# A change to a kernel

A Trainium2 kernel in Tile. Each change is traced through the code before it is run; then its result is given, and at the end why.

## The inputs

From the reference program:

~~~python
D_MODEL = 2048
BATCH = 1
SEQ = 512
DEPTH = 2
DEC_BATCH = 8
DEC_SEQ = 1
PAST_LEN = 2048
PAGE_SIZE = 128
ATT_WIDTH = D_MODEL // 2
RWKV_WIDTH = D_MODEL - ATT_WIDTH
HEAD_DIM = 64
N_Q_HEADS = ATT_WIDTH // HEAD_DIM
N_KV_HEADS = 4
GQA_GROUP = N_Q_HEADS // N_KV_HEADS
KV_WIDTH = N_KV_HEADS * HEAD_DIM
WINDOW = 128
BLOCK = WINDOW
ROT_DIM = HEAD_DIM // 4
ROPE_THETA = 500000.0
RW_HEAD = 64
RW_HEADS = RWKV_WIDTH // RW_HEAD
DECAY_LORA = 64
ICLR_LORA = 64
NORM_EPS = 1e-5
GN_EPS = 64e-5
NEG_BIG = -1e30
Q_OFF = 0
KA_OFF = Q_OFF + ATT_WIDTH
VA_OFF = KA_OFF + KV_WIDTH
R_OFF = VA_OFF + KV_WIDTH
KR_OFF = R_OFF + RWKV_WIDTH
VR_OFF = KR_OFF + RWKV_WIDTH
WD_OFF = VR_OFF + RWKV_WIDTH
AD_OFF = WD_OFF + DECAY_LORA
GA_OFF = AD_OFF + ICLR_LORA
GR_OFF = GA_OFF + ATT_WIDTH
IN_WIDTH = GR_OFF + RWKV_WIDTH
SHIFT_DIM = GA_OFF - R_OFF
kernel_name = "hymba_swa_sink_rwkv7_adaln_step"
_drawn_inputs = setup_inputs
def setup_inputs(seed: int = 0) -> dict:
    key = jax.random.key(seed)
    ks = jax.random.split(key, 25)
    f32 = jnp.float32
    def nrm(k, shape, s):
        return jax.random.normal(k, shape, f32) * s
    return {
        "x_prompt": nrm(ks[0], (BATCH, SEQ, D_MODEL), 1.0),
        "x_sample": nrm(ks[1], (DEC_BATCH, DEC_SEQ, D_MODEL), 1.0),
        "cache_k": nrm(ks[2], (DEPTH, DEC_BATCH, WINDOW, N_KV_HEADS, HEAD_DIM), 1.0),
        "cache_v": nrm(ks[3], (DEPTH, DEC_BATCH, WINDOW, N_KV_HEADS, HEAD_DIM), 1.0),
        "state_wkv": nrm(ks[4], (DEPTH, DEC_BATCH, RW_HEADS, RW_HEAD, RW_HEAD), 1.0),
        "state_shift": nrm(ks[5], (DEPTH, DEC_BATCH, SHIFT_DIM), 1.0),
        "c_prompt": nrm(ks[6], (BATCH, D_MODEL), 1.0),
        "c_sample": nrm(ks[7], (DEC_BATCH, D_MODEL), 1.0),
        "norm_g": 1.0 + nrm(ks[8], (DEPTH, D_MODEL), 0.01),
        "w_ada": nrm(ks[9], (DEPTH, D_MODEL, 3 * D_MODEL), 0.5 * D_MODEL ** -0.5),
        "b_ada": nrm(ks[10], (DEPTH, 3 * D_MODEL), 0.01),
        "w_in": nrm(ks[11], (DEPTH, D_MODEL, IN_WIDTH), D_MODEL ** -0.5),
        "mu_shift": jax.random.uniform(ks[12], (DEPTH, SHIFT_DIM), f32),
        "w0": nrm(ks[13], (DEPTH, RWKV_WIDTH), 0.5),
        "w_decay": nrm(ks[14], (DEPTH, DECAY_LORA, RWKV_WIDTH), 0.1),
        "a0": nrm(ks[15], (DEPTH, RWKV_WIDTH), 0.1),
        "w_iclr": nrm(ks[16], (DEPTH, ICLR_LORA, RWKV_WIDTH), 0.1),
        "k_k": 1.0 + nrm(ks[17], (DEPTH, RWKV_WIDTH), 0.1),
        "k_a": 1.0 + nrm(ks[18], (DEPTH, RWKV_WIDTH), 0.1),
        "r_k": nrm(ks[19], (DEPTH, RW_HEADS, RW_HEAD), 0.1),
        "ln_w": 1.0 + nrm(ks[20], (DEPTH, RWKV_WIDTH), 0.1),
        "ln_b": nrm(ks[21], (DEPTH, RWKV_WIDTH), 0.01),
        "sinks": nrm(ks[22], (DEPTH, N_Q_HEADS), 0.5),
        "w_out": nrm(ks[23], (DEPTH, D_MODEL, D_MODEL), D_MODEL ** -0.5),
        "final_g": 1.0 + nrm(ks[24], (D_MODEL,), 0.01),
    }
def setup_inputs(seed=0):
    import zlib
    import numpy as np
    out = dict(_drawn_inputs(seed))
    spreads = {}
    factors = {'norm_g': 4.019, 'ln_w': 2.931, 'ln_b': 21.444, 'sinks': 30.631, 'final_g': 31.186}
    for name, (base, spread) in spreads.items():
        noise = np.random.default_rng([zlib.crc32(name.encode()), seed]).standard_normal(out[name].shape)
        drawn = base * np.exp(spread * noise) if base else spread * noise
        out[name] = __import__('jax').numpy.asarray(drawn.astype(out[name].dtype))
    for name, factor in factors.items():
        out[name] = (out[name] * factor).astype(out[name].dtype)
    return out
~~~

## The kernel

This version passes the check below. Parts that the changes do not touch are left out, as marked.

~~~python
from contextlib import ExitStack
import numpy as np
import concourse.bass as bass
import concourse.tile as tile
from concourse import mybir
from concourse._compat import with_exitstack
F32 = mybir.dt.float32
F32R = mybir.dt.float32r
AF = mybir.ActivationFunctionType
ALU = mybir.AluOpType
AX = mybir.AxisListType
PSUM = bass.MemoryType.PSUM
DRAM = bass.MemoryType.DRAM
L = 2
D = 2048
KT = 16
T = 512
B = 8
N = T + B
NH = N // 2
SHT = 25
EPS = 1e-5
GN_EPS = 64e-5
NW2 = 66
RAWS = 6
DEC = float(np.exp(-0.5))
T_LORA = 0
T_R, T_KR, T_VR = 1, 2, 3
T_K = 25
T_V = 27
T_Q = 29
T_GR = 37
T_GA = 45
NT = 53
P_MU = 0
P_KK = 25
P_KA = 33
P_RK = 41
P_W0 = 49
P_A0 = 57
P_LNW = 65
P_LNB = 73
P_NG = 81
P_BADA = 97
P_SINK = 145
P_SINKS = 161
NP = 162
C_ID = 0
C_BONES = 128
C_CMAT = 256
C_ROT = 384
C_ONES = 512
C_WM = 640
C_AM = 768
C_SEL = 1024
C_ID64 = 1152
C_ZM = 1216
C_RST = 1224
C_RC = C_RST + N
C_RS = C_RC + N
C_IDX = C_RS + N
NC = C_IDX + 256
KO = [8, 9, 10, 11, 12, 13, 0, 1, 2, 3, 4, 5, 6, 7, 14, 15]
QS = [(P, m) for P in range(2) for m in range(4)]
def _order():
    o = [("L",)]
    for p in range(8):
        o += [("P", p, i) for i in range(3)]
        if p >= 2:
            o.append(("R", p - 2))
    o += [("K", 0), ("V", 0), ("K", 1), ("V", 1)]
    o += [("Q",) + q for q in QS]
    o += [("R", 6), ("R", 7)]
    o += [("A", i) for i in range(8)]
    return o
ORDER = _order()
SIDE = 2
DIST = 8
ADA = 60
class Side:
    def __init__(self):
        self.active = []
        self.count = 0
        self.last = 0
    def add(self, gen):
        self.active.append([self.count, gen])
    def run(self, item):
        try:
            w = next(item[1])
        except StopIteration:
            self.active.remove(item)
            return
        item[0] = self.count + (w or DIST)
    def tick(self):
        self.count += 1
        if self.count - self.last < SIDE or not self.active:
            return
        item = min(self.active, key=lambda x: x[0])
        if item[0] <= self.count:
            self.last = self.count
            self.run(item)
    def drain(self, until=None):
        while self.active and not (until and until()):
            item = min(self.active, key=lambda x: x[0])
            self.count = max(self.count, item[0])
            self.run(item)
@with_exitstack
def body(ctx, tc, xt, ct, consts, pars, wada, win, wout, lora, sst, swkv, ck, cv, cvn, fing,
# ... lines 109 to 111 left out
    cpool = ctx.enter_context(tc.tile_pool(name="const", bufs=1))
    wp = ctx.enter_context(tc.tile_pool(name="wp", bufs=4))
    lay = ctx.enter_context(tc.tile_pool(name="lay", bufs=1))
    wk = ctx.enter_context(tc.tile_pool(name="wk", bufs=1))
    sm = ctx.enter_context(tc.tile_pool(name="sm", bufs=4))
    accp = ctx.enter_context(tc.tile_pool(name="accp", bufs=2, space=PSUM))
    psp = ctx.enter_context(tc.tile_pool(name="psp", bufs=4, space=PSUM))
    dp = ctx.enter_context(tc.tile_pool(name="dp", bufs=2, space=DRAM))
    ctx.enter_context(tc.manual_schedule())
    side = Side()
    def t2(shape, name, dt=F32):
        return wk.tile(shape, dt, tag="t2", name=name, bufs=NW2)
    def ps1(name):
        return psp.tile([128, 512], F32, tag="ps", name=name)
    def v2(ap):
        return ap.rearrange("p (a b) -> p a b", a=2)
    cs = t2([128, KT * 32], "cs")
    sy.dma_start(out=cs.rearrange("p (k r) -> p k r", r=32), in_=ct)
    cst = cpool.tile([128, NC], F32, name="cst")
    par = cpool.tile([128, L, NP], F32, name="par")
    fg = cpool.tile([128, KT], F32, name="fg")
# ... lines 133 to 149 left out
    cT = cpool.tile([128, KT, 32], F32, name="cT")
# ... lines 151 to 153 left out
    ve.tensor_scalar(out=cT, in0=ch.rearrange("p (k r) -> p k r", r=32), scalar1=0.5, scalar2=None,
                     op0=ALU.mult)
    bia = cpool.tile([128, 1], F32, name="bia")
    ve.memset(bia, 64 * GN_EPS)
    mhalf = cpool.tile([128, 8], F32, name="mhalf")
    ve.memset(mhalf, -0.5)
    omu = cpool.tile([128, L, SHT], F32, name="omu")
    ve.tensor_scalar(out=omu, in0=par[:, :, P_MU:P_MU + SHT], scalar1=-1.0, scalar2=1.0,
                     op0=ALU.mult, op1=ALU.add)
    hwa = cpool.tile([128, L, 16], F32, name="hwa")
    ve.tensor_scalar(out=hwa, in0=par[:, :, P_W0:P_W0 + 16], scalar1=0.5, scalar2=None, op0=ALU.mult)
    hka = cpool.tile([128, L, 8], F32, name="hka")
    ve.tensor_scalar(out=hka, in0=par[:, :, P_KA:P_KA + 8], scalar1=0.5, scalar2=None, op0=ALU.mult)
    oka = cpool.tile([128, L, 8], F32, name="oka")
    ve.tensor_scalar(out=oka, in0=hka, scalar1=-1.0, scalar2=1.0, op0=ALU.mult, op1=ALU.add)
    lnw8 = cpool.tile([128, L, 8], F32, name="lnw8")
    ve.tensor_scalar(out=lnw8, in0=par[:, :, P_LNW:P_LNW + 8], scalar1=8.0, scalar2=None, op0=ALU.mult)
    nsk = cpool.tile([128, L, 17], F32, name="nsk")
    ve.tensor_scalar(out=nsk, in0=par[:, :, P_SINK:P_SINK + 17], scalar1=-1.0, scalar2=None, op0=ALU.mult)
    mbd = [[cpool.tile([128, 128], F32, name=f"mbd{i}{j}") for j in range(2)] for i in range(2)]
    for i in range(2):
        for j in range(2):
            ge.memset(mbd[i][j], 0.0)
    mods = [lay.tile([128, 3, KT, 9], F32, tag="mod", name=f"mod{l}", bufs=2) for l in range(L)]
    x1 = dp.tile([128, KT, N], F32, tag="x1", name="x1", bufs=1)
    yd = dp.tile([L, 128, 8, N], F32, tag="yd", name="yd", bufs=1)
    def ada(l, blocks, w, ahead):
        mod = mods[l]
        jobs = [(n, k) for n in blocks for k in range(KT)]
        raws = {}
        def load(i):
            if i < len(jobs):
                n, k = jobs[i]
                raws[i] = [t2([128, 512], "rawa") for _ in range(w // 128)]
                for j, raw in enumerate(raws[i]):
                    c = 4 * w * n + 512 * j
                    sy.dma_start(out=raw, in_=wada[l, k * 128:(k + 1) * 128, c:c + 512])
        for i in range(ahead):
            load(i)
        yield ADA
        for i, (n, k) in enumerate(jobs):
            if k == 0:
                ap = ps1("adps")
            raw = raws.pop(i)
            for g in range(4):
                pe.matmul(ap[32 * g:32 * g + 32, 0:w], cT[:, k, :],
                          raw[g] if w == 512 else raw[0][:, 128 * g:128 * g + 128],
                          start=(k == 0), stop=(k == KT - 1))
            load(i + ahead)
            if k < KT - 1:
                yield ADA
                continue
            asb = t2([128, 512], "asb")
            se.copy(out=asb[:, 0:w], in_=ap[:, 0:w])
            yield
            q = n * w // 512
            tp = ps1("adT")
            for j in range(w // 128):
                pe.transpose(tp[:, 128 * j:128 * j + 128], asb[:, 128 * j:128 * j + 128], ident)
            for j in range(w // 128):
                ts = slice(j, 16, 4) if w == 512 else slice(4 * (n % 4), 4 * (n % 4) + 4)
                m = mod[:, q, ts]
                bada = par[:, l, P_BADA + 16 * q:P_BADA + 16 * q + 16]
                ve.tensor_tensor(
                    out=m, in0=tp[:, 128 * j:128 * j + 128].rearrange("p (g r) -> p g r", r=32)[:, :, 0:9],
                    in1=bada[:, ts].unsqueeze(2).to_broadcast([128, 4, 9]), op=ALU.add)
                if q == 1:
                    ve.tensor_scalar(out=m, in0=m, scalar1=1.0, scalar2=None, op0=ALU.add)
                    ve.tensor_tensor(out=m, in0=m, in1=par[:, l, P_NG:P_NG + 16][:, ts].unsqueeze(2)
                                     .to_broadcast([128, 4, 9]), op=ALU.mult)
            yield
    number = {"L": lambda: T_LORA, "P": lambda p, i: 1 + 3 * p + i, "K": lambda i: T_K + i, "V": lambda i: T_V + i,
              "Q": lambda P, m: T_Q + 4 * P + m, "R": lambda i: T_GR + i, "A": lambda i: T_GA + i}
    tiles = [number[it[0]](*it[1:]) for it in ORDER]
    wsrc = [src for l in range(L) for src in [win[l, t] for t in tiles] + [wout[l, t] for t in range(KT)]]
    wseq = []
    for b in range(0, len(wsrc), NT + KT):
# ... lines 231 to 234 left out
    def load_w(n):
        if n < len(wseq):
            i, q = wseq[n]
            raws[n] = wp.tile([128, 4, 128], F32, tag="raw", name="raw", bufs=RAWS)
            sy.dma_start(out=raws[n], in_=wsrc[i][:, 4 * q:4 * q + 4, :])
    def split_w(n, hold=False):
        if n < len(wseq):
            raw = raws.pop(n)
            hi = wp.tile([128, 4, 128], F32R, tag="hi", name="hi")
            lo = wp.tile([128, 4, 128], F32R, tag="lo", name="lo")
            se.copy(out=hi, in_=raw)
            ve.tensor_tensor(out=lo, in0=raw, in1=hi, op=ALU.subtract)
            splits[wseq[n]] = (n, hi, lo)
            if hold:
                later.append(n + RAWS)
            else:
                load_w(n + RAWS)
    def acc_tile(name):
        return accp.tile([128, 2, 512], F32, tag="acc", name=name)
    def quarter(ps, i, q, hh, hl, hold=False):
        n, hi, lo = splits.pop((i, q))
        for k in range(4 * q, 4 * q + 4):
            for j, (a, b) in enumerate(((hi, hh[k]), (hi, hl[k]), (lo, hh[k]))):
                for h in range(2):
                    pe.matmul(ps[:, h, 0:NH], a[:, k % 4], b[:, h * NH:(h + 1) * NH],
                              start=(k == 0 and j == 0), stop=(k == KT - 1 and j == 2))
                    if not (k == KT - 1 and j == 2):
                        side.tick()
        split_w(n + 4, hold)
    def gemm(i, hh, hl, name):
        ps = acc_tile(name)
        for q in range(4):
            quarter(ps, i, q, hh, hl)
        return ps[:, :, 0:NH]
    def mm520(lhsT, rhs, name):
        r = []
        for h in range(2):
            p = ps1(name)
            pe.matmul(p[:, 0:NH], lhsT, rhs[:, h * NH:(h + 1) * NH], start=True, stop=True)
            r.append(p[:, 0:NH])
        return r
    def sumsq(k, x, acc):
        sq = t2([128, N], "sq")
        se.activation(out=sq, in_=x, func=AF.Square)
        if k == 0:
            ve.tensor_copy(acc, sq)
        else:
            ve.tensor_tensor(out=acc, in0=acc, in1=sq, op=ALU.add)
    def rms(acc):
        ps = ps1("rms")
        for n in range(4):
            pe.matmul(ps[:, n:n + 1], acc[:, 128 * n:128 * n + 128], ones[:, 0:1], start=True, stop=True)
        pe.matmul(ps[0:B, 4:5], acc[:, T:N], ones[:, 0:1], start=True, stop=True)
        v = sm.tile([128, 8], F32, tag="rmsv", name="rmsv", bufs=2)
        ve.memset(v, 1.0)
        ve.tensor_scalar(out=v[:, 0:4], in0=ps[:, 0:4], scalar1=1.0 / D, scalar2=EPS, op0=ALU.mult, op1=ALU.add)
        ve.tensor_scalar(out=v[0:B, 4:5], in0=ps[0:B, 4:5], scalar1=1.0 / D, scalar2=EPS, op0=ALU.mult,
                         op1=ALU.add)
        r = sm.tile([128, 8], F32, tag="rmsr", name="rmsr", bufs=2)
        ge.tensor_tensor(out=r[:, 0:5], in0=v[:, 0:5], in1=mhalf[:, 0:5], op=ALU.pow)
        rstd = t2([128, N], "rstd")
        for g in range(2):
            pb = ps1("rmsb")
            for n in range(2):
                pe.matmul(pb[:, 128 * n:128 * n + 128], r[:, 2 * g + n:2 * g + n + 1].to_broadcast([128, 128]), ident,
                          start=True, stop=True)
            if g:
                pe.matmul(pb[:, 256:256 + B], r[0:B, 4:5].to_broadcast([B, 128]), ident[0:B, 0:B], start=True,
                          stop=True)
            w = 256 + (B if g else 0)
            if g:
                se.copy(out=rstd[:, 256:256 + w], in_=pb[:, 0:w])
            else:
                ve.tensor_copy(rstd[:, 0:w], pb[:, 0:w])
        return rstd
    def norm(l, rstd, xb, xs, ks, hh, hl):
        mod = mods[l]
        sl = slice(ks[0], ks[-1] + 1)
        xk = xs[:, sl]
        ve.tensor_tensor(out=xk, in0=xk, in1=rstd[:, T:N].unsqueeze(1).to_broadcast([128, len(ks), B]), op=ALU.mult)
        ve.tensor_tensor(out=xk, in0=xk, in1=mod[:, 1, sl, 1:9], op=ALU.mult)
        ve.tensor_tensor(out=xk, in0=xk, in1=mod[:, 0, sl, 1:9], op=ALU.add)
        xns = {}
        def scaled(k):
            xns[k] = t2([128, T], "xn")
            ve.scalar_tensor_tensor(out=xns[k], in0=xb[k][:, 0:T], scalar=mod[:, 1, k, 0:1], in1=rstd[:, 0:T],
                                    op0=ALU.mult, op1=ALU.mult)
        scaled(ks[0])
        for k in ks:
            xn = xns.pop(k)
            a = t2([128, N], "hh", F32R)
            b = t2([128, N], "hl", F32R)
            se.activation(out=a[:, 0:T], in_=xn, func=AF.Identity, bias=mod[:, 0, k, 0:1])
            se.copy(out=a[:, T:N], in_=xs[:, k])
            if k < ks[-1]:
                scaled(k + 1)
            ve.scalar_tensor_tensor(out=b[:, 0:T], in0=xn, scalar=mod[:, 0, k, 0:1], in1=a[:, 0:T],
                                    op0=ALU.add, op1=ALU.subtract)
            ve.tensor_tensor(out=b[:, T:N], in0=xs[:, k], in1=a[:, T:N], op=ALU.subtract)
            hh.append(a)
            hl.append(b)
    def layer(l, base, hh, hl, xprev, xnext, started=()):
        mod = mods[l]
        sstl = lay.tile([128, SHT, B], F32, tag="sst", name="sstl", bufs=1)
        sy.dma_start(out=sstl, in_=sst[l])
        stash = lay.tile([128, SHT, 9], F32, tag="stash", name="stash", bufs=1)
        dl = lay.tile([128, N], F32, tag="dl", name="dl")
        ysa = lay.tile([128, 8, B], F32, tag="ysa", name="ysa")
        yb = {}
        yo = {}
        def shifted(ps, j, name):
            prev = t2([128, 528], "prev")
            ve.memset(prev[:, 0:1], 0.0)
            se.copy(out=v2(prev[:, 1:N + 1]), in_=ps)
            ve.tensor_copy(stash[:, j, :], ps[:, 1, NH - 9:NH])
            m = t2([128, N], name)
            se.activation(out=v2(m), in_=ps, func=AF.Identity, scale=omu[:, l, j:j + 1])
            ve.tensor_copy(prev[:, T:N], sstl[:, j, :])
            ve.scalar_tensor_tensor(out=m, in0=prev[:, 0:N], scalar=par[:, l, P_MU + j:P_MU + j + 1], in1=m,
                                    op0=ALU.mult, op1=ALU.add)
            return m
        def lora_in(ps):
            dm = shifted(ps, 24, "dm")
            se.activation(out=dl[0:64], in_=dm[0:64], func=AF.Tanh)
            se.copy(out=dl[64:128], in_=dm[64:128])
        def chain(p, r, kr, v):
            pc = lambda c: par[:, l, c + p:c + p + 1]
            lw = sm.tile([128, 128], F32, tag="lw", name="lw", bufs=2)
            sy.dma_start(out=lw, in_=lora[l, :, 128 * p:128 * p + 128])
            yield 24
            smp = sm.tile([128, 6, B], F32, tag="smp", name="smp", bufs=3)
            sg = t2([128, N], "sg")
            ta = t2([128, N], "ta")
            for h in range(2):
                sl = slice(h * NH, (h + 1) * NH)
                z = ps1("zw")
                pe.matmul(z[:, 0:NH], lw[0:64], dl[0:64, sl], start=True, stop=True)
                se.activation(out=sg[:, sl], in_=z[:, 0:NH], func=AF.Tanh, scale=0.5, bias=hwa[:, l, p:p + 1])
                yield 4
                z = ps1("za")
                pe.matmul(z[:, 0:NH], lw[64:128], dl[64:128, sl], start=True, stop=True)
                se.activation(out=ta[:, sl], in_=z[:, 0:NH], func=AF.Tanh, scale=0.5,
                              bias=hwa[:, l, 8 + p:9 + p])
                yield 4
            rn = t2([128, N], "rn")
            se.activation(out=rn, in_=kr, func=AF.Square, scale=pc(P_KK))
            ve.tensor_scalar(out=sg, in0=sg, scalar1=1.0, scalar2=None, op0=ALU.add)
            yield
            pi = t2([128, N], "pi")
            ve.tensor_tensor_scan(out=pi, data0=rst, data1=sg, initial=0.0, op0=ALU.mult, op1=ALU.add)
            rn2 = t2([128, N], "rn2")
            for h in range(2):
                pp = ps1("kkn")
                pe.matmul(pp[:, 0:NH], bones, rn[:, h * NH:(h + 1) * NH], start=True, stop=True)
                ve.tensor_scalar(out=rn2[:, h * NH:(h + 1) * NH], in0=pp[:, 0:NH], scalar1=1e-24, scalar2=None,
                                 op0=ALU.max)
                yield 4
            pt = t2([128, 528], "pt")
            ptv = pt[:, 0:520].rearrange("p (c t) -> p c t", t=65)
            ge.memset(ptv[:, :, 0:1], 1.0)
            se.activation(out=ptv[:, :, 1:65], in_=pi[:, 0:T].rearrange("p (c t) -> p c t", t=64),
                          func=AF.Exp, scale=-0.5 * DEC)
            se.activation(out=smp[:, 5], in_=pi[:, T:N], func=AF.Exp, scale=-0.5 * DEC)
            se.activation(out=pi[:, 0:T], in_=pi[:, 0:T], func=AF.Exp, scale=0.5 * DEC)
            pend8 = sm.tile([128, 8], F32, tag="pend", name="pend", bufs=3)
            ge.tensor_copy(pend8, ptv[:, :, 64])
            k = t2([128, N], "k")
            ve.tensor_scalar(out=k, in0=ta, scalar1=hka[:, l, p:p + 1], scalar2=oka[:, l, p:p + 1],
                             op0=ALU.mult, op1=ALU.add)
            yield
            se.activation(out=rn2, in_=rn2, func=AF.Ln)
            se.activation(out=rn2, in_=rn2, func=AF.Exp, scale=-0.5)
            ve.tensor_tensor(out=k, in0=k, in1=kr, op=ALU.mult)
            yield
            kk = rn2
            ve.scalar_tensor_tensor(out=kk, in0=kr, scalar=pc(P_KK), in1=rn2, op0=ALU.mult, op1=ALU.mult)
            yield
            ka = ta
            ve.scalar_tensor_tensor(out=ka, in0=ta, scalar=1.0, in1=kk, op0=ALU.add, op1=ALU.mult)
            yield
            rk = t2([128, N], "rk")
            ve.scalar_tensor_tensor(out=rk, in0=r, scalar=pc(P_RK), in1=k, op0=ALU.mult, op1=ALU.mult)
            for i, x in enumerate((r, kk, ka, k, v)):
                ge.tensor_copy(smp[:, i], x[:, T:N])
            yield
            c64 = lambda ap: ap[:, 0:T].rearrange("p (c t) -> p c t", t=64)
            qk = []
            kb = []
            for g in range(2):
                gs = slice(4 * g, 4 * g + 4)
                a = t2([128, 4, 2, 64], "qk")
                ve.tensor_tensor(out=a[:, :, 0], in0=c64(r)[:, gs], in1=ptv[:, gs, 1:65], op=ALU.mult)
                yield
                ve.tensor_tensor(out=a[:, :, 1], in0=c64(kk)[:, gs], in1=ptv[:, gs, 0:64], op=ALU.mult)
                qk.append(a)
                yield
                b = t2([128, 4, 2, 64], "kb")
                ve.tensor_tensor(out=b[:, :, 0], in0=c64(k)[:, gs], in1=c64(pi)[:, gs], op=ALU.mult)
                yield
                ve.scalar_tensor_tensor(out=b[:, :, 1], in0=c64(ka)[:, gs], scalar=-0.5, in1=c64(pi)[:, gs],
                                        op0=ALU.mult, op1=ALU.mult)
                kb.append(b)
                yield
            bc = lambda ap: ap.unsqueeze(2).to_broadcast([128, B, 64])
            at = [[], []]
            d1 = dp.tile([2, 16, 32, 32], F32, tag="d1", name="d1")
            for g in range(2):
                for h in range(2):
                    hs = slice(64 * h, 64 * h + 64)
                    ps = ps1("atp").rearrange("p (x t) -> p x t", t=128)
                    for e in range(4):
                        pe.matmul(ps[:, e, :], kb[g][hs, e].rearrange("p a t -> p (a t)"),
                                  qk[g][hs, e].rearrange("p a t -> p (a t)"), start=True, stop=True)
                    a = t2([128, 4, 128], "at")
                    ve.tensor_tensor(out=a, in0=ps, in1=wmask.unsqueeze(1).to_broadcast([128, 4, 128]),
                                     op=ALU.mult)
                    at[h].append(a)
                    yield
                    for b in range(2):
                        sy.dma_start(out=d1[b, 8 * h + 4 * g:8 * h + 4 * g + 4].rearrange("c s t -> s c t"),
                                     in_=a[64 + 32 * b:96 + 32 * b, :, 64 + 32 * b:96 + 32 * b])
            b2 = t2([128, N], "b2")
            for h in range(2):
                sl = slice(h * NH, (h + 1) * NH)
                pp = ps1("bp")
                pe.matmul(pp[:, 0:NH], bones, rk[:, sl], start=True, stop=True)
                ve.tensor_tensor(out=b2[:, sl], in0=pp[:, 0:NH], in1=v[:, sl], op=ALU.mult)
                yield
            f = wk.tile([128, 32, 32], F32, tag="inv", name="f", bufs=1)
            for j in range(4):
                sy.dma_start(out=f[j:128:4], in_=d1.rearrange("b c s t -> (b c) s t"))
            xi = wk.tile([128, 8, 32], F32, tag="xi", name="xi", bufs=1)
            ge.tensor_copy(xi, idx)
            tmp = wk.tile([128, 8, 31], F32, tag="invt", name="tmp", bufs=1)
# ... lines 469 to 479 left out
                        pe.transpose(ps[:, e, :], kb[g][:, e].rearrange("p a t -> p (a t)"), ident)
                    b = t2([128, 4, 128], "kbt")
                    se.copy(out=b, in_=ps)
                    kbt.append(b)
                if s in (15, 25):
                    g = (s - 5) // 10 - 1
                    ps = ps1("vT").rearrange("p (x t) -> p x t", t=128)
                    for e in range(4):
                        c = 4 * g + e
                        pe.transpose(ps[0:64, e, :], v[:, 64 * c:64 * c + 64], ident)
                    b = t2([128, 4, 128], "sv")
                    se.copy(out=b[0:64], in_=ps[0:64])
                    sv.append(b)
                yield 6 if s < 20 else 4
            yield 24
            d2 = dp.tile([2, 16, 32, 32], F32, tag="d2", name="d2")
            sy.dma_start(out=d2.rearrange("b c (j i) t -> (b c j) i t", j=4), in_=xi)
            yield 24
            xT = []
            for h in range(2):
                a = t2([128, 8, 64], "xT")
                ge.memset(a[96:128, :, 0:32], 0.0)
                for b in range(2):
                    sy.dma_start(out=a[64 + 32 * b:96 + 32 * b, :, 32 * b:32 * b + 32],
                                 in_=d2[b, 8 * h:8 * h + 8].rearrange("c j t -> j c t"))
                xT.append(a)
            yield 32
            x1s, pas = [], []
            for h in range(2):
                x1s.append(sm.tile([128, 8, 32], F32, tag="x1", name="x1", bufs=2))
                ve.transpose(out=x1s[h][64:96], in_=xT[h][64:96, :, 0:32])
            yield
            for h in range(2):
                pas.append(ps1("t2a").rearrange("p (x t) -> p x t", t=32))
                for e in range(8):
                    pe.matmul(pas[h][96:128, e, :], at[h][e // 4][64:96, e % 4, 96:128], x1s[h][64:96, e, :],
                              start=True, stop=True)
                ve.tensor_copy(x1s[h][96:128], pas[h][96:128, 0:8])
                yield 4
            for h in range(2):
                for e in range(8):
                    pe.matmul(pas[h][64:96, 8 + e, :], x1s[h][96:128, e, :], xT[h][96:128, e, 32:64], start=True,
                              stop=True)
                ve.tensor_copy(xT[h][64:96, :, 32:64], pas[h][64:96, 8:16])
                yield 4
            y = t2([128, N], "y")
            for c in range(8):
                if c == 6:
                    st = t2([128, B, 64], "st")
                    sy.dma_start(out=st, in_=swkv[l, p])
                g, e = c // 4, c % 4
                m0, m1 = mbd[p % 2][c % 2], mbd[p % 2][1 - c % 2]
                ps = ps1("seq")
                rp, sp, mn, yp = ps[64:128, 0:128], ps[64:128, 128:256], ps[:, 256:320], ps[:, 320:384]
                if c:
                    pe.matmul(rp, qk[g][:, e, 1], m0, start=True, stop=False)
                for h in range(2):
                    hs = slice(64 * h, 64 * h + 64)
                    pe.matmul(rp[:, hs], at[h][g][0:64, e, 64:128], sv[g][0:64, e, hs], start=(c == 0),
                              stop=(c == 0 or h == 1))
                rr = sm.tile([128, 128], F32, tag="rr", name="rr", bufs=2)
                ve.tensor_copy(rr[64:128], rp)
                yield
                if c:
                    mp = sm.tile([128, 128], F32, tag="mp", name="mp", bufs=2)
                    se.activation(out=mp, in_=m0, func=AF.Copy, scale=pend8[:, c:c + 1])
                for h in range(2):
                    hs = slice(64 * h, 64 * h + 64)
                    pe.matmul(sp[:, hs], xT[h][64:128, c], rr[64:128, hs], start=True, stop=True)
                ve.tensor_copy(sv[g][64:128, e], sp)
                yield
                for h in range(2):
                    hs = slice(64 * h, 64 * h + 64)
                    pe.matmul(mn[hs], kbt[g][:, e, hs], sv[g][:, e, hs], start=True, stop=True)
                for h in range(2):
                    hs = slice(64 * h, 64 * h + 64)
                    pe.matmul(yp[hs], sv[g][:, e, hs], at[h][g][:, e, 0:64], start=True, stop=(c == 0))
                if c:
                    pe.matmul(yp, m0, qk[g][:, e, 0], start=False, stop=True)
                for h in range(2):
                    hs = slice(64 * h, 64 * h + 64)
                    if c:
                        ve.scalar_tensor_tensor(out=m1[hs, hs], in0=mn[hs], scalar=pend8[hs, c:c + 1],
                                                in1=mp[hs, hs], op0=ALU.mult, op1=ALU.add)
                    else:
                        ve.tensor_scalar(out=m1[hs, hs], in0=mn[hs], scalar1=pend8[hs, c:c + 1],
                                         scalar2=None, op0=ALU.mult)
                se.copy(out=y[:, 64 * c:64 * c + 64], in_=yp)
                yield
            for h in range(2):
                sy.dma_start(out=o_sp[l, p, 64 * h:64 * h + 64], in_=m1[64 * h:64 * h + 64, 64 * h:64 * h + 64])
            sa = t2([128, B, 64], "sa")
            ve.tensor_tensor(out=sa, in0=st, in1=bc(smp[:, 1]), op=ALU.mult)
            yield
            ps = ps1("sab")
            pe.matmul(ps, bones, sa.rearrange("p b i -> p (b i)"), start=True, stop=True)
            vz = t2([128, B, 64], "vz")
            ve.tensor_tensor(out=vz, in0=id64.unsqueeze(1).to_broadcast([128, B, 64]), in1=bc(smp[:, 4]),
                             op=ALU.mult)
            yield
            ve.scalar_tensor_tensor(out=sa, in0=ps.rearrange("p (b i) -> p b i", b=B), scalar=-0.5,
                                    in1=bc(smp[:, 2]), op0=ALU.mult, op1=ALU.mult)
            ps = ps1("vb")
            pe.matmul(ps, bones, vz.rearrange("p b i -> p (b i)"), start=True, stop=True)
            yield
            ve.tensor_tensor(out=st, in0=st, in1=bc(smp[:, 5]), op=ALU.mult)
            ve.tensor_tensor(out=vz, in0=ps.rearrange("p (b i) -> p b i", b=B), in1=bc(smp[:, 3]), op=ALU.mult)
            yield
            ve.tensor_tensor(out=st, in0=st, in1=sa, op=ALU.add)
            ve.tensor_tensor(out=st, in0=st, in1=vz, op=ALU.add)
            sy.dma_start(out=o_ss[l, p], in_=st)
            yield 12
            ps = ps1("ys")
            for b in range(B):
                for h in range(2):
                    hs = slice(64 * h, 64 * h + 64)
                    pe.matmul(ps[hs, b:b + 1], st[hs, b], smp[hs, 0, b:b + 1], start=True, stop=True)
            ve.tensor_copy(y[:, T:N], ps[:, 0:B])
            yield
            ycs = t2([128, N], "ycs")
            s2 = t2([128, N], "s2")
            for h in range(2):
                sl = slice(h * NH, (h + 1) * NH)
                yc = ps1("yc")
                pe.matmul(yc[:, 0:NH], cmat, y[:, sl], start=True, stop=True)
                se.copy(out=ycs[:, sl], in_=yc[:, 0:NH])
                yield 4
            se.activation(out=s2, in_=ycs, func=AF.Square)
            yield
            vps = []
            for h in range(2):
                vp = ps1("vp")
                vps.append(vp)
                pe.matmul(vp[:, 0:NH], bones, s2[:, h * NH:(h + 1) * NH], start=True, stop=True)
            for h in range(2):
                se.activation(out=s2[:, h * NH:(h + 1) * NH], in_=vps[h][:, 0:NH], func=AF.Ln, bias=bia[:, 0:1])
            se.activation(out=s2, in_=s2, func=AF.Exp, scale=-0.5)
            yield
            ve.scalar_tensor_tensor(out=s2, in0=ycs, scalar=lnw8[:, l, p:p + 1], in1=s2, op0=ALU.mult, op1=ALU.mult)
            yield
            ve.scalar_tensor_tensor(out=b2, in0=s2, scalar=pc(P_LNB), in1=b2, op0=ALU.add, op1=ALU.add)
            yb[8 + p] = b2
        def rope(ps, scale, o):
            a = t2([128, N], "qa")
            se.activation(out=v2(a), in_=ps, func=AF.Copy, scale=scale)
            yield
            for h in range(2):
                sl = slice(h * NH, (h + 1) * NH)
                pp = ps1("rot")
                pe.matmul(pp[:, 0:NH], rotm, a[:, sl], start=True, stop=True)
                ve.tensor_tensor(out=o[:, sl], in0=pp[:, 0:NH], in1=rs[:, sl], op=ALU.mult)
                yield 4
            ve.tensor_tensor(out=a, in0=a, in1=rc, op=ALU.mult)
            ve.tensor_tensor(out=o, in0=o, in1=a, op=ALU.add)
        kT, vT, vtok = {}, {}, {}
        qs = []
        def keys(P, ps):
            kt = t2([128, N], "kT")
            yield from rope(ps, 1.0, kt)
            kT[P] = kt
            sy.dma_start(out=o_kp[l, :, P], in_=kt[:, T - 128:T])
        def values(P, ps):
# ... lines 642 to 645 left out
            vs = lay.tile([128, B], F32, tag=f"vs{P}", name="vs")
# ... lines 647 to 655 left out
        def attend(P, m, ps):
            q = t2([128, N], "q")
            yield from rope(ps, 0.125, q)
            if not qs:
                qs.append(t2([128, 2, B, 32], "qs"))
# ... lines 661 to 663 left out
            if len(done_q) == 8:
                side.add(attend_samples())
            yield
            ya = t2([128, T], "ya")
            col = 8 * P + 2 * m
            for n0 in range(0, 4, 2):
                s = []
                mx = sm.tile([128, 2, 4], F32, tag="mx", name="mx", bufs=4)
                es = sm.tile([128, 2, 4], F32, tag="es", name="es", bufs=4)
# ... lines 673 to 733 left out
        def attend_samples():
            sy.dma_start(out=o_vs[l], in_=cvn[l, :, 1:128, :])
            pn = sm.tile([128, B], F32, tag="pn", name="pn", bufs=1)
            osb = sm.tile([128, 2, B, 4], F32, tag="osb", name="osb", bufs=1)
            osp = sm.tile([128, 2, B, 4], F32, tag="osp", name="osp", bufs=1)
            kc, vc = {}, {}
            def load(b):
                if b < B:
                    kc[b] = t2([128, 2, 132], "ktc")
                    sy.dma_start(out=kc[b][:, :, 0:128], in_=ck[l, :, :, b, :])
                    vc[b] = t2([128, 256], "vc")
                    sy.dma_start(out=vc[b], in_=cv[l, :, b, :])
            load(0)
            yield 24
            for b in range(B):
# ... lines 749 to 760 left out
                st4 = sm.tile([128, 4], F32, tag="st4", name="st4", bufs=4)
# ... lines 762 to 786 left out
            z = sm.tile([128, 2, B, 4], F32, tag="z", name="z", bufs=1)
# ... lines 788 to 799 left out
        def split_y(k, y):
            a = t2([128, N], "yh", F32R)
            b = t2([128, N], "yl", F32R)
            se.copy(out=a, in_=y)
            ve.tensor_tensor(out=b, in0=y, in1=a, op=ALU.subtract)
            yo[k] = (a, b)
        def gate(k, ps):
            side.drain(lambda: k in yb and (k >= 8 or done_s))
            th = t2([128, N], "th")
            se.activation(out=v2(th), in_=ps, func=AF.Tanh, scale=0.5)
            ve.scalar_tensor_tensor(out=v2(th), in0=v2(th), scalar=1.0, in1=ps, op0=ALU.add, op1=ALU.mult)
            y = yb.pop(k)
            if k >= 8:
                ve.scalar_tensor_tensor(out=th, in0=y, scalar=0.5, in1=th, op0=ALU.mult, op1=ALU.mult)
                sy.dma_start(out=yd[l, :, k - 8], in_=th)
                return
            ve.scalar_tensor_tensor(out=th[:, 0:T], in0=y, scalar=0.5, in1=th[:, 0:T], op0=ALU.mult, op1=ALU.mult)
            ve.scalar_tensor_tensor(out=th[:, T:N], in0=ysa[:, k], scalar=0.5, in1=th[:, T:N], op0=ALU.mult,
                                    op1=ALU.mult)
            split_y(k, th)
        def reload(ks):
            ys = {}
            for k in ks:
                ys[k] = t2([128, N], "yre")
                sy.dma_start(out=ys[k], in_=yd[l, :, k - 8])
                yield 24
                split_y(k, ys[k])
                yield 24
        pr = {}
        for t, it in enumerate(ORDER):
            kind, i = it[0], it[1:]
            ps = started[t][:, :, 0:NH] if t < len(started) else gemm(base + t, hh, hl, "ps" + kind)
            if kind == "L":
                lora_in(ps)
            elif kind == "P":
                pr[i] = shifted(ps, 8 * i[1] + i[0], ("r", "kr", "v")[i[1]])
                if i[1] == 2:
                    side.add(chain(i[0], *(pr.pop((i[0], j)) for j in range(3))))
            elif kind == "K":
                side.add(keys(i[0], ps))
            elif kind == "V":
                side.add(values(i[0], ps))
            elif kind == "Q":
                side.add(attend(*i, ps))
            elif kind == "R":
                gate(8 + i[0], ps)
                if i[0] == 7:
                    side.add(reload(range(8, 14)))
            elif kind == "A":
                gate(i[0], ps)
        side.drain(lambda: all(k in yo for k in KO[:14]))
        sy.dma_start(out=o_sh[l], in_=stash)
        for k in KO[14:]:
            y = t2([128, N], "yre")
            sy.dma_start(out=y, in_=yd[l, :, k - 8])
            split_y(k, y)
        acc = lay.tile([128, N], F32, tag="ssq", name="acc", bufs=1)
        xb = []
        xs = lay.tile([128, KT, B], F32, tag="xs", name="xsn", bufs=1)
        yh, yl = [yo[k][0] for k in KO], [yo[k][1] for k in KO]
        for m in range(KT):
            xo = t2([128, N], "xo")
            sy.dma_start(out=xo, in_=xprev[:, m])
            ps = gemm(base + NT + m, yh, yl, "psO")
            xn = t2([128, N], "xnew")
            xb.append(xn)
            ve.scalar_tensor_tensor(out=xn[:, 0:NH], in0=ps[:, 0], scalar=mod[:, 2, m, 0:1], in1=xo[:, 0:NH],
                                    op0=ALU.mult, op1=ALU.add)
            ve.scalar_tensor_tensor(out=xn[:, NH:T], in0=ps[:, 1, 0:T - NH], scalar=mod[:, 2, m, 0:1],
                                    in1=xo[:, NH:T], op0=ALU.mult, op1=ALU.add)
            ve.tensor_tensor(out=xs[:, m], in0=ps[:, 1, T - NH:NH], in1=mod[:, 2, m, 1:9], op=ALU.mult)
            ve.tensor_tensor(out=xs[:, m], in0=xs[:, m], in1=xo[:, T:N], op=ALU.add)
            ve.tensor_copy(xn[:, T:N], xs[:, m])
            if xnext is not None:
                sy.dma_start(out=xnext[:, m], in_=xn)
            sumsq(m, xn, acc)
        side.drain()
        return acc, xb, xs
    first = ada(0, [n for q in range(4) for n in (q, 4 + q)], 128, 12)
    next(first)
    xb = []
    acc = lay.tile([128, N], F32, tag="ssq", name="acc0", bufs=1)
    for k in range(KT):
        x = t2([128, N], "x")
        nc.scalar.dma_start(out=x, in_=xt[:, k])
        xb.append(x)
    xs = lay.tile([128, KT, B], F32, tag="xs", name="xs", bufs=1)
    nc.scalar.dma_start(out=xs, in_=xt[:, :, T:N])
    def half(n):
        for _ in range(KT + 1):
            next(first)
    hh, hl = [], []
    started = []
    for q in range(4):
        half(q)
        if q == 0:
            for k in range(KT):
                sumsq(k, xb[k], acc)
            for n in range(RAWS):
                load_w(n)
            started = [acc_tile("psS"), acc_tile("psS")]
            rstd = rms(acc)
            for n in range(4):
                split_w(n, n > 1)
        else:
            if q == 3:
                for n in later:
                    load_w(n)
            for i in range(2):
                quarter(started[i], i, q - 1, hh, hl, q < 3)
        half(4 + q)
        norm(0, rstd, xb, xs, range(4 * q, 4 * q + 4), hh, hl)
    for i in range(2):
        quarter(started[i], i, 3, hh, hl)
    def modulation():
        yield from ada(0, [2], 512, 1)
        yield from ada(1, range(3), 512, 1)
    side.add(modulation())
    acc, xb, xs = layer(0, 0, hh, hl, xt, x1, started)
    hh, hl = [], []
    norm(1, rms(acc), xb, xs, range(KT), hh, hl)
    started = [acc_tile("psS"), acc_tile("psS")]
    for q in range(4):
        for i in range(2):
            quarter(started[i], NT + KT + i, q, hh, hl)
    acc, xb, xs = layer(1, NT + KT, hh, hl, x1, None, started)
    rstd = rms(acc)
    for k in range(KT):
        o = t2([128, N], "yo")
        ve.scalar_tensor_tensor(out=o, in0=xb[k], scalar=fg[:, k:k + 1], in1=rstd, op0=ALU.mult, op1=ALU.mult)
        sy.dma_start(out=o_y[:, k], in_=o)
def _q_heads():
    return [[8 * P + 4 * u + m for u in range(2)] for P in range(2) for m in range(4)]
def _columns():
    r = np.arange
    cols = [r(4608, 4736)]
    for p in range(8):
        cols += [o + 128 * p + r(128) for o in (1536, 2560, 3584)]
    cols += [1024 + r(128), 1152 + r(128), 1280 + r(128), 1408 + r(128)]
    heads = [np.concatenate([64 * h + r(64) for h in hs]) for hs in _q_heads()]
    cols += heads
    cols += [5760 + 128 * p + r(128) for p in range(8)]
    cols += [4736 + h for h in heads]
    rows = heads + [1024 + 128 * p + r(128) for p in range(8)]
    return np.concatenate(cols), np.concatenate([rows[k] for k in KO])
def _constants():
# ... lines 946 to 989 left out
    c[:, C_IDX:] = np.tile(np.eye(32).reshape(4, 256), (32, 1))
# ... lines 991 to 1026 left out
_OUTS = [
# ... lines 1028 to 1037 left out
def _results(r):
    tr = lambda x, *ax: np.ascontiguousarray(np.transpose(x, ax))
    y = tr(r["y"], 2, 1, 0).reshape(N, D)
    cache = lambda x: tr(x.reshape(L, 2, 64, 2, 128), 0, 4, 3, 1, 2).reshape(L, 1, 128, 4, 64)
    sp = tr(r["sp"].reshape(L, 8, 2, 64, 64), 0, 1, 2, 4, 3).reshape(L, 1, 16, 64, 64)
    sh = tr(r["sh"], 0, 3, 2, 1).reshape(L, 9, SHT * 128)
    ks = tr(r["ks"].reshape(L, 2, 64, 2, B, 128), 0, 4, 5, 3, 1, 2).reshape(L, B, 128, 4, 64)
    vn = tr(r["vn"].reshape(L, 2, 64, 2, B), 0, 4, 3, 1, 2).reshape(L, B, 1, 256)
    vs = np.concatenate([r["vs"], vn], axis=2).reshape(L, B, 128, 4, 64)
    ss = tr(r["ss"].reshape(L, 8, 2, 64, B, 64), 0, 4, 1, 2, 5, 3).reshape(L, B, 16, 64, 64)
    return (y[None, 0:T], y[T:, None], cache(r["kp"]), cache(r["vp"]), sp, sh[:, 0:1], ks, vs, ss, sh[:, 1:9])
def kernel(**inputs):
    import concourse.bacc as _bacc
    import concourse.tile as _tile
    from concourse import mybir as _mybir
    from concourse.bass_utils import run_bass_kernel_spmd as _run
    nc = _bacc.Bacc("TRN2", target_bir_lowering=False, num_devices=1)
    arrays, args = {}, []
    for name, a in _arrays(inputs).items():
        arrays[f"in_{name}_dram"] = a
        args.append(nc.dram_tensor(f"in_{name}_dram", a.shape, _mybir.dt.from_np(a.dtype), kind="ExternalInput").ap())
    for name, shape in _OUTS:
        args.append(nc.dram_tensor(f"out_{name}_dram", shape, F32, kind="ExternalOutput").ap())
# ... lines 1061 to 1065 left out
~~~

## The check

Each version is built for the chip and then run in the instruction-level simulator with its race detector on. The run must end, and the outputs must be finite and agree with the reference within bounds. A version can fail by a data race, a semaphore race, a deadlock, NaN or inf, wrong values, a read of memory that it has not written, or a refusal by the build. The simulator fills memory that was never written with NaN and refuses most reads of bytes that still belong to an earlier tile. Tile gives a tile its slot at its first write; tiles of one tag take their slots in the order in which the code first writes them, while other ready work may be reordered; a deadlock over slots is found when the kernel is built. The race detector takes semaphore waits and drains, with what follows from them, as order. Queue order serves between TensorE's matmuls and transposes, except in the row-tile case below; on another engine it does not order a compute instruction's write after an earlier compute instruction's read, whatever the distance. It also counts as data races, when nothing orders them, two engines on one PSUM bank and 32-partition quadrant, reads included; two matmuls from different row tiles of one tiling mode into one bank and quadrant; and two Pool instructions in which different Q7 cores both read or both write the same 16 partitions, the cores being counted from each operand's start partition. A wait on an engine's compute instruction covers its earlier compute instructions. Most reads of SBUF or PSUM bytes last written under another tensor's name are refused, padding included.

## Change 1, to the kernel above

~~~diff
--- before.py
+++ after.py
@@ -77,6 +77,7 @@
 SIDE = 2
 DIST = 8
 ADA = 60
+SEQ = 14
 class Side:
     def __init__(self):
         self.active = []
@@ -379,7 +380,7 @@
             rn = t2([128, N], "rn")
             se.activation(out=rn, in_=kr, func=AF.Square, scale=pc(P_KK))
             ve.tensor_scalar(out=sg, in0=sg, scalar1=1.0, scalar2=None, op0=ALU.add)
-            yield
+            yield 16
             pi = t2([128, N], "pi")
             ve.tensor_tensor_scan(out=pi, data0=rst, data1=sg, initial=0.0, op0=ALU.mult, op1=ALU.add)
             rn2 = t2([128, N], "rn2")
@@ -503,7 +504,7 @@
                     sy.dma_start(out=a[64 + 32 * b:96 + 32 * b, :, 32 * b:32 * b + 32],
                                  in_=d2[b, 8 * h:8 * h + 8].rearrange("c j t -> j c t"))
                 xT.append(a)
-            yield 32
+            yield 60
             x1s, pas = [], []
             for h in range(2):
                 x1s.append(sm.tile([128, 8, 32], F32, tag="x1", name="x1", bufs=2))
@@ -539,7 +540,7 @@
                               stop=(c == 0 or h == 1))
                 rr = sm.tile([128, 128], F32, tag="rr", name="rr", bufs=2)
                 ve.tensor_copy(rr[64:128], rp)
-                yield
+                yield SEQ
                 if c:
                     mp = sm.tile([128, 128], F32, tag="mp", name="mp", bufs=2)
                     se.activation(out=mp, in_=m0, func=AF.Copy, scale=pend8[:, c:c + 1])
@@ -547,7 +548,7 @@
                     hs = slice(64 * h, 64 * h + 64)
                     pe.matmul(sp[:, hs], xT[h][64:128, c], rr[64:128, hs], start=True, stop=True)
                 ve.tensor_copy(sv[g][64:128, e], sp)
-                yield
+                yield SEQ
                 for h in range(2):
                     hs = slice(64 * h, 64 * h + 64)
                     pe.matmul(mn[hs], kbt[g][:, e, hs], sv[g][:, e, hs], start=True, stop=True)
@@ -565,12 +566,12 @@
                         ve.tensor_scalar(out=m1[hs, hs], in0=mn[hs], scalar1=pend8[hs, c:c + 1],
                                          scalar2=None, op0=ALU.mult)
                 se.copy(out=y[:, 64 * c:64 * c + 64], in_=yp)
-                yield
+                yield SEQ
             for h in range(2):
                 sy.dma_start(out=o_sp[l, p, 64 * h:64 * h + 64], in_=m1[64 * h:64 * h + 64, 64 * h:64 * h + 64])
             sa = t2([128, B, 64], "sa")
             ve.tensor_tensor(out=sa, in0=st, in1=bc(smp[:, 1]), op=ALU.mult)
-            yield
+            yield 24
             ps = ps1("sab")
             pe.matmul(ps, bones, sa.rearrange("p b i -> p (b i)"), start=True, stop=True)
             vz = t2([128, B, 64], "vz")
@@ -588,7 +589,7 @@
             ve.tensor_tensor(out=st, in0=st, in1=sa, op=ALU.add)
             ve.tensor_tensor(out=st, in0=st, in1=vz, op=ALU.add)
             sy.dma_start(out=o_ss[l, p], in_=st)
-            yield 12
+            yield 24
             ps = ps1("ys")
             for b in range(B):
                 for h in range(2):
@@ -605,7 +606,7 @@
                 se.copy(out=ycs[:, sl], in_=yc[:, 0:NH])
                 yield 4
             se.activation(out=s2, in_=ycs, func=AF.Square)
-            yield
+            yield 20
             vps = []
             for h in range(2):
                 vp = ps1("vp")
~~~

### Trace

1. The diff, in order.
   - `SEQ = 14` is a new module constant. It is read only in `chain`, and no other printed line defines `SEQ`.
   - `yield 16` replaces `yield` (DIST 8) after `rn`; t2 tiles sg, ta and rn are live there.
   - `yield 60` replaces `yield 32` after `xT`; two t2 tiles xT are live there.
   - `yield SEQ` replaces three plain yields per `c`, for 8 trips. PSUM tag "ps", sm tags rr and mp, and t2 tiles qk, at, kbt, sv, xT and y are involved.
   - `yield 24` after `sa`, `yield 24` for `yield 12` after `o_ss`, and `yield 20` after the square into `s2` touch t2 tiles st, sa, y, b2, ycs and s2.
   No instruction, shape or operand changes. Only the order in which side generators are interleaved with GEMMs changes.

2. Legality of the values. `item[0] = self.count + (w or DIST)` takes any integer, and `SEQ` is bound before `chain` runs. That closes the naming question. What remains is lifetime: the new order holds tiles across more of the other generators' work.

3. Ages in one chain, in counts after `side.add`, without queueing delay.
   - New: sg/ta at 24, rn at 40, pi at 56, pt/k at 64, kk 80, rk 96, qk/kb 104 to 160, at 168 to 192, b2 200, f at 216.
   - The loop over `s` has left-out lines. Its printed part yields 6 below s=20 and 4 after, and it reaches s=25, so it costs roughly 160 counts.
   - Then xT at about 427, x1s at 487, and the sequence starts at about 511. Each `c` takes 42, so c=3 ends near 665, c=7 near 847, and the chain near 971.
   - Old: the sequence starts at about 475 with 24 per `c`; c=3 ends near 563, c=7 near 667, and the chain near 751.

4. When chains are added. One GEMM has 4·4·3·2 = 96 matmuls, and the last does not tick, so 95 counts. `ORDER` puts no "R" between P0, P1 and P2, because `if p >= 2`. Taking chain 0's add as count 0, chain 1 is added at 285 and chain 2 at 570. The first `gate(8)` comes after R0, at 665. Nothing drains before that.

5. Does `yb` still arrive in time? `gate` calls `side.drain(lambda: k in yb ...)`, which runs the generators until chain 0 has finished. A longer chain is therefore completed rather than read too early. Value order through `mbd[p % 2]` also holds: chain 2 is added only at 570, so it reaches its sequence long after chain 0 has ended. Wrong values by that route are excluded.

6. Does tag t2 still fit? It has `NW2 = 66` slots. Base load during P of layer 0:
   - `hh` and `hl`: 16 + 16 = 32 tiles, read by every later P GEMM.
   - `modulation()` runs `ada(..., 512, 1)`: `t2(...) for _ in range(w // 128)` gives 4 raw tiles, reloaded in the step that consumes them, so 4 are always held.
   That is 36, leaving 30 for the chains, the P results waiting in `pr`, and temporaries.

7. Live t2 tiles in a chain, by age.
   - From 28: r, kr, v, sg, ta = 5. At rn: 6. When pi is first written: 7. From 64: r, kr, v, ta, pi, rn2, pt, k = 8.
   - After b2, in the early loop over `s`: v, 2 qk, 2 kb or kbt, 4 at, b2 = 10. With the first sv (s=15, age near 306): 11. At the second sv, v goes before it is written, so it stays at 11.
   - With xT: 13. From the first `se.copy(out=y...)` at about 539: 2 qk, 4 at, b2, 2 kbt, 2 sv, 2 xT, y = 14.
   - After c=3 the group-0 qk, two at, kbt and sv go: 9. With st at c=6: 10.

8. Old order at the tight place. At count 563 chain 0 leaves its 14, before chain 2 exists. With chain 1 at 278 (10 tiles) and up to 4 for r, kr, prev and the tile being shifted, the total is 36 + 14 + 10 + 4 = 64. Near 640, chain 0 has 10, chain 1 has 11 and chain 2 has 8: 36 + 29 = 65. Both fit within 66, so the tally agrees with the passing code.

9. New order at the same place. At count 612 chain 0 is at age about 612, inside c=2 (595 to 637), and still holds all 14: at[h][0], qk[0], kbt[0] and sv[0] are read again at c=3. Chain 1 is at about 327 and holds 11. Chain 2 is at 42 and writes `rn`, so it has 6. The sum is 36 + 14 + 11 + 6 = 67.
   At 634 chain 2 writes pt and k and has 8: 36 + 14 + 11 + 8 = 69.

10. Could queueing delay avoid it? `SIDE = 2` runs one step per two counts, so coincident steps slip by about two counts each. If chain 1 lags so far that it has 10, chain 2 at `pi` gives 36 + 14 + 10 + 7 = 67, and pt with k gives 68. Delay of chain 0 only keeps its 14 longer; c=3 is due to end at 665 or later, while chain 2 passes 64 well before. Reaching the 9-tile state by 634 would need chain 0 to run ahead of its own yields, and before the drain at 665 the code has no way to do that.

11. What happens to the 67th tile? Its first write needs a released slot, and a release needs all accessors of an older tile. Every one of the 66 holders has a reader later in code: hh/hl in the following GEMMs, chain 0's group in c=3, chain 1's in its sequence.
    Under `tc.manual_schedule()` those come after the blocked write. Letting other ready work move ahead does not free chain 0 either: its c=3 needs a "ps" tile that follows, in the same tag, the "kkn" tile of chain 2. That tile's matmul reads the blocked `rn` (or, one step later, later tiles stand behind `pi`/`pt`). The wait is a cycle.

12. Remaining places. The "ps" tag has 4 slots. During the R0 drain, chain 0's `seq` tile spans yields until age 847, `ada` holds `ap` across 16 jobs, and chain 1 holds two `t2a` tiles near 495 to 507. Chain 2's next psum request could be a fifth. That is a second, later slot cycle of the same kind.
    smp and pend (3 buffers) hold, because chain 3 is added after chain 0 has drained. rr and mp each live over at most two steps. Lines of `attend`, `attend_samples` and `values` are left out and do not enter this tally.

13. Weighing: no new race or operand appears, and values would be unchanged if the slots sufficed. The slower sequence keeps 14 tiles of chain 0 alive while chain 2 starts, taking t2 to 67 and then 69 of 66 slots in layer 0. The forecast is a slot deadlock found when the kernel is built.

Verdict before the run: it deadlocks (chance of passing: 10 in 100).

### Result

The version deadlocked.

~~~text
DeadlockException: Deadlock detected!
Tile rn_3237 (needed by I-3238, InstActivation from kernel.py::381) is waiting for a slot of tag 't2' of pool 'wk' (bufs=66); all of that tag's slots are held by at_2111, at_2140, at_2157, at_2191, at_2778, at_2795, at_2841, at_2858, b2_2203, b2_2870, hh_1089, hh_1097, hh_1105, hh_1113, hh_1378, hh_1386, hh_1394, hh_1402, hh_495, hh_503, hh_511, hh_519, hh_792, hh_800, hh_808, hh_816, hl_1090, hl_1098, hl_1106, hl_1114, hl_1379, hl_1387, hl_1395, hl_1403, hl_496, hl_504, hl_512, hl_520, hl_793, hl_801, hl_809, hl_817, kb_2747, kbt_2351, kbt_2506, kbt_3114, kr_2812, qk_1997, qk_2055, qk_2656, q [cut]
Tile raw_3279 (needed by I-3280, InstDMACopy from kernel.py::240) is waiting for a slot of tag 'raw' (without tag= or offset=, a tile's tag is its name) of pool 'wp' (bufs=6); all of that tag's slots are held by raw_2885, raw_2974, raw_3027, raw_3076, raw_3143, raw_3221.
If the tiles on a line above must be live at the same time, raise bufs= for their tag or give some of them another tag.
  line 1062, in kernel: with _tile.TileContext(nc) as tc:
~~~

## Trying a fix

Step 9 found this: `rn_3237`, the Square output of chain 2, is refused one of 66 `t2` slots while chains 0 and 1 hold their tiles; the holder list is cut. Blocked `raw_3279` (6 `raw` slots) follows. At most two chains may overlap, and none three-deep beside `keys`.

~~~diff
--- before.py
+++ after.py
@@ -836,6 +836,8 @@
                 pr[i] = shifted(ps, 8 * i[1] + i[0], ("r", "kr", "v")[i[1]])
                 if i[1] == 2:
+                    side.drain(lambda: i[0] < 2 or 6 + i[0] in yb)
                     side.add(chain(i[0], *(pr.pop((i[0], j)) for j in range(3))))
             elif kind == "K":
+                side.drain(lambda: 14 in yb)
                 side.add(keys(i[0], ps))
             elif kind == "V":
~~~

Chain p now starts only after chain p-2 has put its result in `yb`, and keys start after chain 6. The worst tally becomes 36 + 14 + 11 + 3 = 64, or 65 with `asb`. Tag "ps" peaks at 4: `ap`, one `seq` and two `t2a`. Chain 7 then ends at about the first `attend`. All new yields stay. The left-out `values` and `attend` lines, and slipped steps against a close limit, are the remaining risk; passing is likelier than not. Chance of passing: 72 in 100.

The patched version passed the check.

The pass confirms that the two drains together cure the slot deadlock, though they add more order than needed: chain p waits for the end of chain p-2, where by the `t2` tally the end of its loop over `c` already leaves room. Clearing c=3 would not suffice under the new yields: with the loop over `s` at step 3's length, a chain 2 added at 665 writes its second `qk` at 801 and then has 11 tiles, while chain 0 has 10 and chain 1 has 13, and 36 + 10 + 13 + 11 = 70. "At most two chains may overlap" is stricter than the rule: the sum of the tiles decides, and step 8 fits three chains under the old yields. Some overlap is given up. The tally of 65 and the "ps" peak, past left-out lines, are unproven, as is the need for the `keys` drain; no chip run was made.

## Why change 1 failed

The rule is slot capacity: a first write needs a free slot of its tag, and here all 66 are held by tiles whose last use comes after the blocked write in code order and, under `tc.manual_schedule()`, waits behind it. It comes from the check's account of slots and from `NW2 = 66`. Before the change, shorter yields let chain 0 pass c=3 near count 563, just before chain 2 was added at 564.

On a chip. The build stops while the instructions are being ordered, so no program exists and nothing reaches a chip.

The trace in hindsight. Step 9 decided it. Step 4's 95 counts per GEMM is false: `if not (k == KT - 1 and j == 2)` stands inside the loop over `h`, so two matmuls do not tick and a GEMM gives 94. Chains 1 and 2 are added at 282 and 564, and R0 ends at 658; the counts built on these in steps 4 to 10 move by three to seven, and the tile sums stand. Step 1's "no other printed line defines `SEQ`" is false: the reference program prints `SEQ = 512`, but the kernel is a separate file, so nothing follows from it. Steps 3 and 12 put the end of c=7 at 847, which is the age of the next step; counted as for c=3, the last step of c=7, which reads its `seq` tile for the last time, runs near 833, and near 659 in the old order. No tile sum uses these ages.

The length of the `s` loop (step 3, "roughly 160 counts") rested on left-out lines; a stop at `rn` fits it. Step 10's doubt about queueing delay is settled by that stop.

Step 12's second cycle in "ps" is not established: at nominal ages both `t2a` tiles overlap for counts 781 to 785, when chain 2 is at age 217 to 221, past `bp` at 208 and just past `f` at 216. The patched version does not meet that case, since chain 2 is added only after chain 0 has finished.

To carry over. When a change alters the yields between interleaved generators, add up the tiles of each shared tag held by all generators at the same count, long-lived operands and prefetches included, and compare the sum with `bufs` at each first write.
